# A change to a kernel

A Trainium2 kernel in raw Bass. Each change is traced through the code before it is run; then its result is given, and at the end why.

## The inputs

From the reference program:

~~~python
D_MODEL = 1024
BATCH = 1
SEQ = 256
DEPTH = 1
CHUNK = 64
N_PREV_CHUNKS = 8
HEAD_DIM = 64
N_HEADS_A = 8
REL_CLIP = 128
N_HEADS_B = 8
N_KV_B = 2
N_IDX_HEADS = 8
IDX_DIM = 64
TOPK_MAX = 256
Q_BLOCK = 128
ROPE_THETA = 500000.0
ROT_DIM = HEAD_DIM // 4
D_FF = 2816
EPS = 1e-6
WIDTH_A = N_HEADS_A * HEAD_DIM
WIDTH_B = N_HEADS_B * HEAD_DIM
WIDTH_KV_B = N_KV_B * HEAD_DIM
SPLIT_SIZES = (WIDTH_A, WIDTH_A, WIDTH_A,
               WIDTH_B, WIDTH_KV_B, WIDTH_KV_B,
               N_IDX_HEADS * IDX_DIM, IDX_DIM,
               N_IDX_HEADS,
               D_MODEL, D_MODEL)
D_IN = sum(SPLIT_SIZES)
DEPTH_2 = 4
N_MIXERS = 3
SB_HEADS = 16
SB_HEAD_DIM = D_MODEL // SB_HEADS
SB_Q_BLOCK = 128
CONV_WIDTH = 3
GLA_HEADS = 4
GLA_DK = D_MODEL // 2
GLA_DV = D_MODEL
GLA_DK_HEAD = GLA_DK // GLA_HEADS
GLA_DV_HEAD = GLA_DV // GLA_HEADS
GLA_GATE_RANK = 16
GLA_GATE_NORMALIZER = 16.0
GLA_CHUNK = 64
D_FF_2 = 4 * D_MODEL
RMS_EPS = 1e-6
_drawn_inputs = setup_inputs
def setup_inputs(seed=0):
    out = dict(first_inputs(seed))
    for name, value in second_inputs(seed + 1).items():
        if name != "x":
            out[name + "_2"] = value
    return out
def setup_inputs(seed=0):
    import zlib
    import numpy as np
    out = dict(_drawn_inputs(seed))
    spreads = {}
    factors = {'n3_g': 3.928, 'gla_b_gate_2': 3.127, 'gla_head_norm_2': 6.81}
    for name, (base, spread) in spreads.items():
        noise = np.random.default_rng([zlib.crc32(name.encode()), seed]).standard_normal(out[name].shape)
        drawn = base * np.exp(spread * noise) if base else spread * noise
        out[name] = __import__('jax').numpy.asarray(drawn.astype(out[name].dtype))
    for name, factor in factors.items():
        out[name] = (out[name] * factor).astype(out[name].dtype)
    return out
~~~

## The kernel

This version passes the check below. Parts that the changes do not touch are left out, as marked.

~~~python
from contextlib import ExitStack
import numpy as np
import concourse.bass as bass
from concourse import mybir
F32 = mybir.dt.float32
F32R = mybir.dt.float32r
ALU = mybir.AluOpType
ACT = mybir.ActivationFunctionType
AX_X = mybir.AxisListType.X
P = 128
SEQ = 256
NT = SEQ // P
# ... lines 13 to 32 left out
SPAN = 384
K_ID, K_ONES, K_GT, K_LT, K_LE, K_COS, K_SIN, KCOLS = 0, 128, 256, 384, 512, 576, 608, 640
# ... lines 35 to 105 left out
    for before, s in zip(st, st[1:]):
# ... lines 107 to 131 left out
def build(nc, x_in, w_parts, gains, const_in, bias_line, conv_w, gla_low, gla_up, gla_b, out):
    STAGES, TOTAL = stage_list()
    with ExitStack() as ctx:
# ... lines 135 to 159 left out
        ps = ctx.enter_context(nc.psum_tensor("ps", [P, 8, BANK], F32))
        ident = const[:, K_ID:K_ID + P]
# ... lines 162 to 176 left out
        spare = [arena[:, 4096 + SPAN * i:4096 + SPAN * (i + 1)] for i in range(6)]
        spare += [proj[:, t, 3072 + SPAN * i:3072 + SPAN * (i + 1)] for t in range(NT) for i in range(5)]
        SA, SN, SL, SW = spare[0:4], spare[4:8], spare[8:12], spare[12:16]
# ... lines 180 to 194 left out
        UPDATE_BANKS = (6, 4, 6)
# ... lines 196 to 254 left out
        p_ready = sem("p_ready")
        ptr_ready = sem("ptr_ready")
        pt_ready = sem("pt_ready")
# ... lines 258 to 320 left out
        def _(sp):
# ... lines 322 to 375 left out
        def _(act):
# ... lines 377 to 588 left out
            def mix_ab(s):
                for b in range(0, 9, 2):
                    copy_t(0, b)
                for h in range(8):
# ... lines 593 to 595 left out
                    nc.scalar.activation(REL[h % 2], ps[:, 4 + h % 4, 0:SPAN], ACT.Relu, scale=0.125).then_inc(ix_relu, 1)
# ... lines 597 to 603 left out
                def pt_copy(u):
# ... lines 605 to 607 left out
                    nc.scalar.activation(PTB[u % 4], ps[:, 6 + u % 2, 0:SPAN], ACT.Copy).then_inc(pt_ready, 1)
# ... lines 609 to 621 left out
            def mix_sb(s):
# ... lines 623 to 627 left out
                for u in range(18):
                    if u < 16:
# ... lines 630 to 632 left out
                        step(nc.scalar.activation(SA[u % 4], ps[:, 4 + u % 2, 0:SPAN], ACT.Abs))
# ... lines 634 to 743 left out
        def _(dve):
# ... lines 745 to 952 left out
            def mix_ab(s):
# ... lines 954 to 984 left out
                def negated(u):
# ... lines 986 to 988 left out
                    bank = ps[:, 4 + u % 2, :]
                    if u < 8:
                        nc.vector.scalar_tensor_tensor(out=SC[u % 4][:, 0:256], in0=bank[:, 0:256], scalar=-0.125,
                                                       in1=BIAS[:, u, 255::-1], op0=ALU.mult, op1=ALU.subtract)
                        nc.vector.scalar_tensor_tensor(out=SC[u % 4][:, 256:384], in0=bank[:, 256:384], scalar=-0.125,
                                                       in1=BIAS[:, u, 127::-1], op0=ALU.mult, op1=ALU.subtract
                                                       ).then_inc(biased, 1)
                    else:
                        nc.vector.scalar_tensor_tensor(out=SC[u % 4], in0=bank[:, 0:SPAN], scalar=-0.125, in1=MSK,
# ... lines 998 to 1036 left out
            def mix_sb(s):
# ... lines 1038 to 1041 left out
                for u in range(18):
                    if u < 16:
# ... lines 1044 to 1046 left out
                        z = ps[:, 4 + u % 2, 0:SPAN]
# ... lines 1048 to 1052 left out
                    if 0 <= v < 16:
# ... lines 1054 to 1057 left out
                        nc.vector.tensor_tensor(SW[v % 4], SL[v % 4], ps[:, 6 + v % 2, 0:SPAN], ALU.subtract
# ... lines 1059 to 1142 left out
            def mix_gla(s, turn):
# ... lines 1144 to 1154 left out
                for n in range(3):
# ... lines 1156 to 1158 left out
                    bank = UPDATE_BANKS[n]
                    if n == 0:
                        nc.vector.tensor_copy(STATES[0], ps[:, bank:bank + 2, :].rearrange("p b n -> p (b n)")).then_inc(state_ready, 1)
                    else:
                        dve.wait_ge(gx_ready, 8)
                        for h in range(4):
                            cols = slice(h * 256, (h + 1) * 256)
                            ins = nc.vector.scalar_tensor_tensor(
                                out=STATES[n][:, cols], in0=STATES[n - 1][:, cols], scalar=EL[:, 4 * h + n:4 * h + n + 1],
                                in1=ps[:, bank + h // 2, (h % 2) * 256:(h % 2 + 1) * 256], op0=ALU.mult, op1=ALU.add)
# ... lines 1169 to 1216 left out
                elif kind == "mix_conv":
                    mix_conv(s)
                elif kind == "mix_gla":
                    mix_gla(s, STAGES[index + 1])
        @block.gpsimd
        def _(pool):
            step = Steps(pool, pool_step)
            line = bass.AP(tensor=bias_line.tensor, offset=0, ap=[[1, P], [383, 8], [1, 256]])
            pool.wait_ge(const_sem, 16)
            pool.wait_ge(x_tile_in[1], 16)
            pool.wait_ge(raw_in[1], 16)
            pool.dma_start(BIAS, line).then_inc(bias_sem, 16)
            def squared(s):
                up0 = s["n_up"]
                def square(i):
                    pool.wait_ge(relu_ready, i + (s["n_sq"] + 1))
                    if not isinstance(i, int) or i >= 1:
                        pool.wait_ge(ht_ready, i + up0)
                    nc.gpsimd.tensor_tensor(H[:], R[:], R[:], ALU.mult).then_inc(h_ready, 1)
                pool.wait_ge(act_tile0, s["n_ffn"] + 1)
                nc.gpsimd.tensor_tensor(H[:, 0, :], R[:, 0, :], R[:, 0, :], ALU.mult)
                pool.wait_ge(relu_ready, s["n_sq"] + 1)
                nc.gpsimd.tensor_tensor(H[:, 1, :], R[:, 1, :], R[:, 1, :], ALU.mult).then_inc(h_ready, 1)
                with pool.Fori(1, FF2_ITERS) as i:
                    square(i)
            def mix_ab(s):
                pool.wait_ge(lin_evac, s["n_lin"] - 10 + 3)
                for t in range(NT):
                    v = proj[:, t, 0:ROPE_HEADS * 64].rearrange("p (h e) -> p h e", e=64)
                    cos = const[:, K_COS + 16 * t:K_COS + 16 * t + 16].unsqueeze(1).to_broadcast([P, ROPE_HEADS, 16])
                    step(nc.gpsimd.tensor_tensor(ROPE_A, v[:, :, 0:16], cos, ALU.mult))
                    for half in (0, 8):
                        sin = const[:, K_SIN + 16 * t + half:K_SIN + 16 * t + half + 8].unsqueeze(1).to_broadcast([P, ROPE_HEADS, 8])
                        step(nc.gpsimd.tensor_tensor(ROPE_B[:, :, half:half + 8], v[:, :, 8 - half:16 - half], sin, ALU.mult))
                    nc.gpsimd.tensor_tensor(v[:, :, 0:16], ROPE_A, ROPE_B, ALU.add).then_inc(rope_done, 1)
                    pool.wait_ge(rope_done, t + 1)
                for u in range(16):
                    pool.wait_ge(rden_ready, u + 1)
                    for t, (a, b) in enumerate(((256, 384), (0, 256))):
                        nc.gpsimd.tensor_scalar(SC[u % 4][:, a:b], SC[u % 4][:, a:b], unit_stat[:, 2, u % 4, t:t + 1], None,
                                                ALU.mult).then_inc(p_ready, 1)
            def mix_sb(s):
                u0 = 16 * s["n_sb"]
                causal = const[:, K_LT:K_LT + P].unsqueeze(1).to_broadcast([P, 2, P])
                def diagonal(buf):
                    return buf.rearrange("p (b n) -> p b n", n=P)[:, 0:3:2, :]
                for u in range(18):
                    if u < 16:
                        pool.wait_ge(sp_ready, u0 + u + 1)
                        nc.gpsimd.tensor_tensor(diagonal(SN[u % 4]), diagonal(SN[u % 4]), causal, ALU.mult).then_inc(spm_ready, 1)
                    v = u - 2
                    if v >= 0:
                        pool.wait_ge(w_exp, u0 + v + 1)
                        nc.gpsimd.tensor_tensor(diagonal(SW[v % 4]), diagonal(SW[v % 4]), causal, ALU.mult).then_inc(w_ready, 1)
            def mix_gla(s):
                pool.wait_ge(qk_act, s["n_qka"] + 2)
                pool.wait_ge(qk_dve, s["n_qkd"] + 2)
                pool.wait_ge(gx_ready, 1)
                nc.gpsimd.tensor_tensor(GQI, GQI, GQK[:, 0:1024], ALU.mult).then_inc(qk_pool, 1)
                pool.wait_ge(gx_ready, 7)
                nc.gpsimd.tensor_tensor(GKS, GKS, GQK[:, 1024:2048], ALU.mult).then_inc(qk_pool, 1)
                pool.wait_ge(swish_ready, 1)
                e = proj[:, :, 0:D]
                nc.gpsimd.tensor_tensor(e, e, proj[:, :, 2 * D:3 * D], ALU.mult).then_inc(swish_done, 1)
            for s in STAGES:
                kind = s["kind"]
                if kind == "squared":
                    squared(s)
                elif kind == "mix_ab":
                    mix_ab(s)
                elif kind == "mix_sb":
                    mix_sb(s)
                elif kind == "mix_conv":
                    pool.wait_ge(lin_evac, s["n_lin"] - 2)
                    for t in range(NT):
                        nc.gpsimd.tensor_tensor(proj[:, t, 0:D], proj[:, t, 0:D], proj[:, t, D:2 * D], ALU.mult
                                                ).then_inc(conv_in, 1)
                elif kind == "mix_gla":
                    mix_gla(s)
        @block.tensor
# ... lines 1297 to 1302 stand in the diff
                nc.tensor.matmul(out_ap, a_hi, wh, start=first, stop=False)
                nc.tensor.matmul(out_ap, a_hi, wl, start=False, stop=False)
                return nc.tensor.matmul(out_ap, a_lo, wh, start=False, stop=last)
            def job(banks, slot_ids, n, pairs_of=None):
                for j, s in enumerate(slot_ids):
                    pe.wait_ge(lo_ready[s], n[s] + 1)
                    for kk in range(PANELS):
                        k = j * PANELS + kk
                        if pairs_of is not None and k % 2 == 0:
                            pe.wait_ge(xlo_ready, 4 * (pairs_of["n_xt"] - 1) + k // 2 + 1)
                        for t in range(NT):
                            ins = split_mm(ps[:, banks[t], :], xhi[:, k, t * P:(t + 1) * P], xlo[:, k, t * P:(t + 1) * P],
                                           s, kk, k == 0, k == KT - 1)
                    ins.then_inc(w_used[s], 1)
            def job_by_tile(s, banks, slot_ids, n, acc=False, tile_done=None):
                turn = s.get("turns_here") if slot_ids[0] == 0 else None
# ... lines 1319 to 1324 stand in the diff
                        for kk in range(PANELS):
                            k = j * PANELS + kk
                            if turn is not None and k % 4 == 0:
                                pe.wait_ge(xlo_ready, 4 * (s["n_xt"] - 1) + 2 * t + k // 4 + 1)
                            elif k == 0:
                                pe.wait_ge(xlo_ready, 4 * s["n_xt"])
                            ins = split_mm(ps[:, banks[t], :], xhi[:, k, t * P:(t + 1) * P], xlo[:, k, t * P:(t + 1) * P],
# ... lines 1332 to 1337 stand in the diff
                            ins.then_inc(w_used[q], 1)
                    if acc:
                        ins.then_inc(acc_ready, 1)
                if acc:
                    pe.wait_ge(acc_ready, NT * (s["n_acc"] + 1))
                    pe.sem_inc(w_used[slot_ids[1]], 1)
            def wide(slot_ids, n, a_hi, a_lo, kt, first, last, bank0=0, last_sem=None):
                for j, s in enumerate(slot_ids):
                    pe.wait_ge(lo_ready[s], n[s] + 1)
                    for kk in range(2):
                        k = 2 * j + kk
                        for t in range(NT):
                            for c in range(2):
                                ins = split_mm(ps[:, bank0 + 2 * t + c, :], a_hi(t, k), a_lo(t, k), s, 2 * kk + c,
                                               first and k == 0, last and k == kt - 1)
                    ins.then_inc(w_used[s] if j + 1 < len(slot_ids) or last_sem is None else last_sem, 1)
            def ffn(s, iters, gated):
                dslots = [2] if gated else [2, 3]
                up0 = s["n_up"]
                kt = 2 if gated else 4
                def up(n):
                    job((4, 5), (0, 1), n)
                def down(i, n, first):
                    pe.wait_ge(hlo_ready, i + (up0 + 1))
                    wide(dslots, n, lambda t, k: hhi[:, t, k, :], lambda t, k: hlo[:, t, k, :], kt, first, False)
                def turn(i, last=False):
                    pe.wait_ge(h_ready, i + (up0 + 1))
                    for t in range(NT):
                        for k in range(kt):
                            ins = nc.tensor.transpose(ps[:, 6 + t, k * P:(k + 1) * P], H[:, t, k * P:(k + 1) * P], ident)
                        if last and t == 0:
                            ins.then_inc(ht_tile0, 1)
# ... lines 1370 to 1375 stand in the diff
                down(0, n, True)
                turn(1)
                base = list(slots.n)
                with pe.Fori(2, iters - 1) as i:
                    n = {q: (i - 2) + base[q] for q in ids}
                    up(n)
                    down(i - 1, n, False)
                    turn(i)
                for q in ids:
                    slots.n[q] += iters - 3
                n = {q: slots.take(q) for q in ids}
                up(n)
                down(iters - 2, n, False)
# ... lines 1389 to 1394 stand in the diff
                    else:
                        pe.wait_ge(hlo_ready, up0 + iters)
                    for j, q in enumerate(dslots):
                        if t == 0:
                            pe.wait_ge(lo_ready[q], n[q] + 1)
                        for kk in range(2):
                            k = 2 * j + kk
                            for c in range(2):
                                ins = split_mm(ps[:, 2 * t + c, :], hhi[:, t, k, :], hlo[:, t, k, :], q, 2 * kk + c,
                                               False, k == kt - 1)
                        if t == NT - 1 and j + 1 < len(dslots):
                            ins.then_inc(w_used[q], 1)
                    ins.then_inc(acc_ready, 1)
                pe.wait_ge(acc_ready, NT * (s["n_acc"] + 1))
                pe.sem_inc(w_used[dslots[-1]], 1)
            def lin(s):
                base = s["n_lin"]
                def two(d, n, first):
                    for c in range(2):
                        if not first:
                            pe.wait_ge(lin_evac, d * 2 + (base + c - 1))
                        ids = (0, 1) if c == 0 else (2, 3)
                        if first and c == 0:
                            job_by_tile(s, (4, 5), ids, n)
                        else:
                            job((4 + 2 * c, 5 + 2 * c), ids, n)
                if s["woven"] is not None:
                    mix = s["woven"]
                    aside = conv_aside if mix["kind"] == "mix_conv" else gla_aside
                    for j in range(2 * s["doubles"]):
                        ids = (0, 1) if j % 2 == 0 else (2, 3)
                        n = {q: slots.take(q) for q in ids}
                        if j == 0:
                            job_by_tile(s, (4, 5), ids, n)
                        else:
                            if j >= 2:
                                pe.wait_ge(lin_evac, base + j - 1)
                            job((4 + 2 * (j % 2), 5 + 2 * (j % 2)), ids, n)
                        aside(mix, j)
                    return
                two(0, {q: slots.take(q) for q in range(4)}, True)
                n0 = list(slots.n)
                with pe.Fori(1, s["doubles"]) as d:
                    two(d, {q: (d - 1) + n0[q] for q in range(4)}, False)
                for q in range(4):
                    slots.n[q] += s["doubles"] - 1
            def out_layer(s, before):
                streamed = before in ("mix_conv", "mix_sb")
                first_pairs = 3 if before == "mix_sb" else 1
                if streamed:
                    pe.wait_ge(xlo_ready, 4 * (s["n_xt"] - 1) + first_pairs)
                    job((0, 2), (0, 1), {q: slots.take(q) for q in (0, 1)}, pairs_of=s)
                else:
                    job_by_tile(s, (0, 2), (0, 1), {q: slots.take(q) for q in (0, 1)})
                job_by_tile(s, (1, 3), (2, 3), {q: slots.take(q) for q in (2, 3)}, acc=True)
            def branch(s):
                pe.wait_ge(xlo_ready, 4 * (s["n_xt"] - 1) + 2)
                wide((0, 1), {q: slots.take(q) for q in (0, 1)}, lambda t, k: xhi[:, k, t * P:(t + 1) * P],
                     lambda t, k: xlo[:, k, t * P:(t + 1) * P], 4, True, True, bank0=4, last_sem=br_ready)
                pe.wait_ge(br_ready, 1)
                pe.sem_inc(w_used[1], 1)
                pe.wait_ge(xlo_ready, 4 * s["n_xt"])
                n = {q: slots.take(q) for q in (2, 3)}
                for t in range(NT):
                    for j, q in enumerate((2, 3)):
                        if t == 0:
                            pe.wait_ge(lo_ready[q], n[q] + 1)
                        for kk in range(2):
                            k = 4 + 2 * j + kk
                            for c in range(2):
                                ins = split_mm(ps[:, 2 * t + c, :], xhi[:, k, t * P:(t + 1) * P], xlo[:, k, t * P:(t + 1) * P],
                                               q, 2 * kk + c, k == 4, k == KT - 1)
                        if t == NT - 1 and j == 0:
                            ins.then_inc(w_used[q], 1)
                    ins.then_inc(br_tile, 1)
                pe.wait_ge(br_tile, NT)
                pe.sem_inc(w_used[3], 1)
            def turn_y(s, t):
                for half in range(2):
                    pe.wait_ge(y_ready, 4 * s["y"] + 2 * t + half + 1)
                    for k in range(4):
                        f = (4 * half + k) * P
                        ins = nc.tensor.transpose(ps[:, 2 * t + half, k * P:(k + 1) * P], Y[:, t, f:f + P], ident)
                    ins.then_inc(tr_ready, 1)
            def turn_tiles(s, columns, before=None):
                for b in range(len(columns) // 2):
                    if before is not None:
                        before(b)
                    if b >= 4:
                        if b % 2 == 0:
                            pe.wait_ge(qk_act, s["n_qka"] + (b - 4) // 2 + 1)
                        else:
                            pe.wait_ge(qk_dve, s["n_qkd"] + (b - 4) // 2 + 1)
                    for j in range(2):
                        for t in range(NT):
                            c = columns[2 * b + j]
                            ins = nc.tensor.transpose(ps[:, b % 4, j * 256 + t * P:j * 256 + (t + 1) * P],
                                                      proj[:, t, c:c + P], ident)
                    ins.then_inc(qk_tr, 1)
                nb = len(columns) // 2
                return nb
            def wait_tiles(s, nb):
                pe.wait_ge(qk_act, s["n_qka"] + (nb + 1) // 2)
                pe.wait_ge(qk_dve, s["n_qkd"] + nb // 2)
            def tile_of(i):
                return arena[:, i * 256:(i + 1) * 256]
            def mix_ab(s):
                jobs0 = s["n_lin"] - 10
                columns = [P * j for j in range(10)] + [C_QA + P * j for j in range(8)]
                def before(b):
                    if b == 0:
                        pe.wait_ge(rope_done, NT)
                    if b == 5:
                        pe.wait_ge(lin_evac, jobs0 + 5)
                nb = turn_tiles(s, columns, before)
                wait_tiles(s, nb)
                def scores(bank, q, k, r):
                    qt, kt = tile_of(q)[64 * r:64 * r + 64, :], tile_of(k)[64 * r:64 * r + 64, :]
# ... lines 1513 to 1523 stand in the diff
                            pe.wait_ge(biased, u - 1)
                        if u < 8:
                            ins = scores(4 + u % 2, 10 + u // 2, 14 + u // 2, u % 2)
                        else:
                            ins = scores(4 + u % 2, (u - 8) // 2, 8, u % 2)
# ... lines 1529 to 1543 stand in the diff
                        o = ps[64 * r:64 * r + 64, pair // 2, (pair % 2) * 256:(pair % 2 + 1) * 256]
                        nc.tensor.matmul(o, proj[:, 0, c:c + 64], PTB[v % 4][:, 0:256], start=True, stop=False)
                        nc.tensor.matmul(o[:, 128:256], proj[:, 1, c:c + 64], PTB[v % 4][:, 256:384], start=False, stop=True
                                         ).then_inc(pv_ready, 1)
            def mix_sb(s):
                u0 = 16 * s["n_sb"]
                pe.wait_ge(lin_evac, s["n_lin"] - 2)
# ... lines 1551 to 1556 stand in the diff
                        if u >= 2:
                            pe.wait_ge(lb_ready, u0 + u - 1)
                        r = u % 2
                        q, k = tile_of(u // 2)[64 * r:64 * r + 64, :], tile_of(8 + u // 2)[64 * r:64 * r + 64, :]
# ... lines 1561 to 1566 stand in the diff
                        if v >= 2:
                            pe.wait_ge(arg_ready, u0 + v - 1)
                        bank, n1 = ps[:, 6 + v % 2, :], SN[v % 4]
                        nc.tensor.matmul(bank[:, 256:384], gt, n1[:, 256:384], start=True, stop=True)
                        nc.tensor.matmul(bank[:, 0:256], gt, n1[:, 0:256], start=True, stop=False)
                        nc.tensor.matmul(bank[:, 128:256], ones, n1[:, 256:384], start=False, stop=True).then_inc(suf_ready, 1)
                    v = u - 4
                    if v >= 0:
                        pe.wait_ge(w_ready, u0 + v + 1)
                        pair, r = v // 2, v % 2
                        c = 2 * D + 64 * v
                        o = ps[64 * r:64 * r + 64, pair // 2, (pair % 2) * 256:(pair % 2 + 1) * 256]
                        nc.tensor.matmul(o, proj[:, 0, c:c + 64], SW[v % 4][:, 0:256], start=True, stop=False)
                        nc.tensor.matmul(o[:, 128:256], proj[:, 1, c:c + 64], SW[v % 4][:, 256:384], start=False, stop=True
                                         ).then_inc(sbpv_ready, 1)
            def conv_aside(s, j):
                if j == 4:
                    pe.wait_ge(conv_in, NT)
                    turn_tiles(s, [P * k for k in range(8)])
            def mix_conv(s):
                wait_tiles(s, 4)
                for b in range(4):
                    if b % 2 == 0:
                        pe.wait_ge(lin_evac, s["n_lin"] - 1 + b // 2)
                    for j in range(2):
                        for t in range(NT):
                            c = 2 * D + (2 * b + j) * P
                            ins = nc.tensor.transpose(ps[:, B_BANKS[b], j * 256 + t * P:j * 256 + (t + 1) * P],
                                                      proj[:, t, c:c + P], ident)
                    ins.then_inc(b_turned, 1)
            def gla_aside(s, j):
                if j == 0:
                    pe.wait_ge(wlow_lo_ready, 1)
                    for k in range(KT):
                        nc.tensor.matmul(ps[0:16, 0, 0:SEQ], WLOW_HI[:, k, :], xhi[:, k, :], start=(k == 0), stop=False)
                        nc.tensor.matmul(ps[0:16, 0, 0:SEQ], WLOW_HI[:, k, :], xlo[:, k, :], start=False, stop=False)
                        nc.tensor.matmul(ps[0:16, 0, 0:SEQ], WLOW_LO[:, k, :], xhi[:, k, :], start=False, stop=(k == KT - 1))
                    pe.wait_ge(norm_ready, s["norms"])
                    for t in range(NT):
                        ins = nc.tensor.matmul(ps[0:16, 0, SEQ + t * P:SEQ + (t + 1) * P],
                                               stat[:, RS, ROW_NORM + t:ROW_NORM + t + 1].to_broadcast([P, 16]), ident,
                                               start=True, stop=True)
                    ins.then_inc(low_ready, 1)
                elif j == 1:
                    pe.wait_ge(small_sem, 64)
                    pe.wait_ge(low_scaled, 1)
                    for h in range(4):
                        ins = nc.tensor.matmul(ps[:, 2 + h // 2, (h % 2) * 256:(h % 2 + 1) * 256], wup[:, h * P:(h + 1) * P],
                                               LOW[0:16, :], start=True, stop=True)
                        if h % 2 == 1:
                            ins.then_inc(gate_ps, 1)
                elif j == 2:
                    pe.wait_ge(gz_ready, 1)
                    pe.wait_ge(lin_evac, s["n_lin"] - 4)
                    turn_tiles(s, [P * k for k in range(8)])
            def mix_gla(s):
                pe.wait_ge(qk_scaled, 5)
                pe.wait_ge(lin_evac, s["n_lin"] - 1)
                for h in range(4):
                    for n in range(4):
                        for a in range(4):
                            w, c = 16 * (a + 1), 4 * h + n
# ... lines 1629 to 1634 stand in the diff
                for i in range(8):
                    ins = nc.tensor.transpose(ps[:, 6 + i // 4, (i % 4) * P:(i % 4 + 1) * P], GKS[:, i * P:(i + 1) * P], ident)
                    if i % 4 == 3:
                        ins.then_inc(kn_ps, 1)
                def head(n, h):
                    t, half = n // 2, 64 * (n % 2)
                    return (ps[half:half + 64, 2 * t + h // 2, (h % 2) * 256:(h % 2 + 1) * 256],
                            proj[half:half + 64, t, D + h * 256:D + (h + 1) * 256])
                def update(n):
                    half = 64 * (n % 2)
                    for h in range(4):
                        ins = nc.tensor.matmul(ps[:, UPDATE_BANKS[n] + h // 2, (h % 2) * 256:(h % 2 + 1) * 256],
                                               GKN[half:half + 64, (2 * h + n // 2) * P:(2 * h + n // 2 + 1) * P], head(n, h)[1],
                                               start=True, stop=True)
                    ins.then_inc(upd_ready, 1)
                def within(n):
                    half = 64 * (n % 2)
                    for h in range(4):
                        o, v = head(n, h)
                        nc.tensor.matmul(o, GS[half:half + 64, (2 * h + n // 2) * 64:(2 * h + n // 2 + 1) * 64], v,
                                         start=(h % 2 == 0), stop=(n == 0 and h % 2 == 1))
                def from_state(n):
                    pe.wait_ge(state_ready, n)
                    for h in range(4):
                        ins = nc.tensor.matmul(head(n, h)[0], GQI[:, (4 * h + n) * 64:(4 * h + n + 1) * 64],
# ... lines 1660 to 1665 stand in the diff
                within(0)
                update(1)
                within(1)
                pe.wait_ge(state_ready, 1)
                update(2)
                within(2)
                within(3)
                from_state(1).then_inc(go_ready, 1)
                from_state(2)
                from_state(3).then_inc(go_ready, 1)
            for index, s in enumerate(STAGES):
                kind = s["kind"]
                if kind == "gated":
                    ffn(s, FF1_ITERS, True)
                elif kind == "squared":
                    ffn(s, FF2_ITERS, False)
                elif kind == "lin":
                    lin(s)
                elif kind == "out":
                    out_layer(s, STAGES[index - 1]["kind"])
                elif kind == "branch":
                    branch(s)
                elif kind == "mix_ab":
                    mix_ab(s)
                elif kind == "mix_sb":
                    mix_sb(s)
                elif kind == "mix_conv":
                    mix_conv(s)
                elif kind == "mix_gla":
                    mix_gla(s)
def tall(w, cols):
    n = w.shape[1] // cols
    return w.reshape(2, PANELS, P, n, cols).transpose(3, 0, 2, 1, 4).reshape(n * 2, P, PANELS * cols)
def flat(w):
    return w.reshape(w.shape[0] // 256, 2, P, D).transpose(0, 2, 1, 3).reshape(-1, P, 2 * D)
def kernel(x, n1_g, ffn1_w_in, ffn1_w_out, n2_g, w_in, rel_bias, w_branch_a, w_branch_b, w_out, n3_g,
           ffn2_w_in, ffn2_w_out, nf_g, norm_gains_2, sb_w_qkv_2, sb_w_o_2, conv_w_in_2, conv_w_2,
           conv_w_out_2, gla_w_in_2, gla_w_gate_up_2, gla_b_gate_2, gla_head_norm_2, gla_w_o_2,
           ffn_w_up_2, ffn_w_down_2):
    import concourse.bacc as _bacc
    from concourse.bass_utils import run_bass_kernel_spmd as _run
    def up_ahead(u, d):
        both = np.concatenate([u[1:], d[:-1]], 1).reshape(-1, P, PART)
        return np.concatenate([u[0], both, d[-1]], 0)
    def gated_parts(wi, wo):
        gate, up = wi[:, :FF1], wi[:, FF1:]
        both = np.concatenate([gate.reshape(D, FF1_ITERS, 1, FF1_STEP), up.reshape(D, FF1_ITERS, 1, FF1_STEP)], 2)
        u = tall(both.reshape(D, FF1_ITERS * BANK), BANK).reshape(FF1_ITERS, 2, P, PART)
        return up_ahead(u, flat(wo).reshape(FF1_ITERS, 1, P, PART))
    def squared_parts(wi, wo):
        u = tall(wi, BANK).reshape(FF2_ITERS, 2, P, PART)
        return up_ahead(u, flat(wo).reshape(FF2_ITERS, 2, P, PART))
    w = w_in[0]
    qa, ka, va, qb, kb, vb, qi, ki, wi, ga, gb = np.split(
        w, [512, 1024, 1536, 2048, 2176, 2304, 2816, 2880, 2888, 3912], axis=1)
    qb = qb.reshape(D, 2, 4, 64).transpose(0, 2, 1, 3).reshape(D, 512)
    w_mix = np.concatenate([qb, qi, kb, ki, ki, vb, wi, np.zeros((D, C_QA - C_WI - 8), w.dtype),
                            qa, ka, va, ga, gb], axis=1)
    w_b = w_branch_b[0].reshape(2, 4, 64, D).transpose(1, 0, 2, 3).reshape(512, D)
    parts = [gated_parts(ffn1_w_in[0], ffn1_w_out[0]), tall(w_mix, BANK), flat(w_branch_a[0]), flat(w_b),
             tall(w_out[0], BANK), gated_parts(ffn2_w_in[0], ffn2_w_out[0])]
    mixers = [(sb_w_qkv_2[0], sb_w_o_2[0]), (np.roll(conv_w_in_2[0], -D, axis=1), conv_w_out_2[0]),
              (gla_w_in_2[0][:, :3072], gla_w_o_2[0]), (sb_w_qkv_2[1], sb_w_o_2[1])]
    gain_list = [n1_g[0], n2_g[0], n3_g[0], nf_g]
    for layer in range(DEPTH2):
        wi_l, wo_l = mixers[layer]
        parts += [tall(wi_l, BANK), tall(wo_l, BANK), squared_parts(ffn_w_up_2[layer], ffn_w_down_2[layer])]
        g = norm_gains_2[layer]
        gain_list += [g[0]] + ([gla_head_norm_2[0].reshape(D)] if layer % 3 == 2 else []) + [g[1], g[2], g[3]]
    rel = rel_bias[0]
    arrays = {
        "x": x[0],
        "w_parts": np.concatenate(parts, 0),
        "gains": np.stack(gain_list),
        "const_in": constants(),
        "bias_line": np.concatenate([rel[:, 1:257], np.repeat(rel[:, 256:257], 127, axis=1)], axis=1),
        "conv_w": conv_w_2[0].reshape(3, KT, P).transpose(2, 1, 0),
        "gla_low": gla_w_in_2[0][:, 3072:].reshape(KT, P, 16).transpose(1, 0, 2),
        "gla_up": gla_w_gate_up_2[0],
        "gla_b": gla_b_gate_2[0].reshape(4, P).transpose(1, 0),
# ... lines 1746 to 1756 left out
~~~

## The check

Each version is built for the chip and then run in the instruction-level simulator with its race detector on. The run must end, and the outputs must be finite and agree with the reference within bounds. A version can fail by a data race, a semaphore race, a deadlock, NaN or inf, wrong values, a read of memory that it has not written, or a refusal by the build. The simulator fills memory that was never written with NaN and refuses most reads of bytes that still belong to an earlier tile.

## Change 1, to the kernel above

~~~diff
--- before.py
+++ after.py
@@ -1297,6 +1297,9 @@
         def _(pe):
             slots = Slots()
             pe.wait_ge(const_sem, 16)
+            def keep_clock(bank, n):
+                for _ in range(n):
+                    nc.tensor.transpose(ps[:, bank, SPAN:SPAN + P], ident, ident)
             def split_mm(out_ap, a_hi, a_lo, w_slot, panel, first, last):
                 wh = whi[w_slot][:, panel * BANK:(panel + 1) * BANK]
                 wl = wlo[w_slot][:, panel * BANK:(panel + 1) * BANK]
@@ -1319,6 +1322,7 @@
                 for t in range(NT):
                     if turn is not None and t == 0:
                         turn_y(turn, 0)
+                        keep_clock(6, 9)
                     for j, q in enumerate(slot_ids):
                         if t == 0:
                             pe.wait_ge(lo_ready[q], n[q] + 1)
@@ -1332,6 +1336,7 @@
                                            q, kk, k == 0, k == KT - 1)
                             if turn is not None and t == 0 and k == 5:
                                 turn_y(turn, 1)
+                                keep_clock(6, 4)
                         if tile_done is not None and t == 0 and j == 1:
                             ins.then_inc(tile_done, 1)
                         if t == NT - 1 and not (acc and j == 1):
@@ -1370,6 +1375,7 @@
                     ins.then_inc(ht_ready, 1)
                 ids = [0, 1] + dslots
                 job_by_tile(s, (4, 5), (0, 1), {q: slots.take(q) for q in (0, 1)}, tile_done=up_tile0)
+                keep_clock(6, 16)
                 turn(0)
                 n = {q: slots.take(q) for q in ids}
                 up(n)
@@ -1389,6 +1395,7 @@
                 turn(iters - 1, last=True)
                 dslots = last_down(dslots)
                 n = {q: slots.take(q) for q in dslots}
+                keep_clock(4, 16)
                 for t in range(NT):
                     if t == 0:
                         pe.wait_ge(hlo_tile0, s["n_ffn"] + 1)
@@ -1513,11 +1520,14 @@
                     nc.tensor.matmul(ps[:, bank, 0:256], qt[:, P:2 * P], kt, start=True, stop=True)
                     return nc.tensor.matmul(ps[:, bank, 256:384], qt[:, 0:P], kt[:, 0:P], start=True, stop=True)
                 pe.wait_ge(lin_evac, s["n_lin"])
+                keep_clock(4, 6)
                 for h in range(8):
                     if h >= 4:
                         pe.wait_ge(ix_relu, h - 3)
+                        keep_clock(4 + h % 4, 2)
                     scores(4 + h % 4, 4 + h // 2, 9, h % 2).then_inc(ix_ready, 1)
                 pe.wait_ge(ix_relu, 8)
+                keep_clock(6, 8)
                 for u in range(19):
                     if u < 16:
                         if u >= 2:
@@ -1529,15 +1539,19 @@
                         ins.then_inc(score_ready, 1)
                     v = u - 2
                     if 0 <= v < 16:
-                        pe.wait_ge(p_ready, 2 * v + 2)
+                        bank = 6 + v % 2
                         if v >= 2:
                             pe.wait_ge(pt_ready, v - 1)
-                        bank = 6 + v % 2
+                        keep_clock(bank, 3)
+                        pe.wait_ge(p_ready, 2 * v + 2)
                         nc.tensor.transpose(ps[:, bank, 0:128], SC[v % 4][:, 256:384], ident)
                         nc.tensor.transpose(ps[:, bank, 128:256], SC[v % 4][:, 0:128], ident)
                         nc.tensor.transpose(ps[:, bank, 256:384], SC[v % 4][:, 128:256], ident).then_inc(ptr_ready, 1)
                     v = u - 3
+                    if v < 0:
+                        keep_clock(6 + u % 2, 10)
                     if v >= 0:
+                        keep_clock(6 + (v + 1) % 2, 3)
                         pe.wait_ge(pt_ready, v + 1)
                         c = C_VA + 64 * v if v < 8 else C_VB + 64 * (v % 2)
                         pair, r = v // 2, v % 2
@@ -1551,6 +1565,7 @@
                 nb = turn_tiles(s, [P * j for j in range(16)])
                 wait_tiles(s, nb)
                 pe.wait_ge(lin_evac, s["n_lin"])
+                keep_clock(4, 4)
                 gt, ones = const[:, K_GT:K_GT + P], const[:, K_ONES:K_ONES + P]
                 for u in range(20):
                     if u < 16:
@@ -1561,6 +1576,8 @@
                         nc.tensor.matmul(ps[:, 4 + u % 2, 0:256], k[:, 0:P], q, start=True, stop=True)
                         nc.tensor.matmul(ps[:, 4 + u % 2, 256:384], k[:, P:2 * P], q[:, P:2 * P], start=True, stop=True
                                          ).then_inc(z_ready, 1)
+                        if u < 2:
+                            keep_clock(4 + u % 2, 10)
                     v = u - 2
                     if 0 <= v < 16:
                         pe.wait_ge(spm_ready, u0 + v + 1)
@@ -1629,6 +1646,8 @@
                             half, col = 64 * (n % 2), (2 * h + n // 2) * 64 + 16 * a
                             ins = nc.tensor.matmul(ps[half:half + w, 4, col:col + 16], GK[a][:, c * w:(c + 1) * w],
                                                    GQX[:, c * 64 + 16 * a:c * 64 + 16 * a + 16], start=True, stop=True)
+                        if n % 2 == 2 - 1:
+                            keep_clock(5, 1)
                 ins.then_inc(gs_ready, 1)
                 pe.wait_ge(qk_pool, 2)
                 pe.wait_ge(lin_evac, s["n_lin"])
@@ -1660,6 +1679,7 @@
                                                STATES[n - 1][:, h * 256:(h + 1) * 256], start=False, stop=(h % 2 == 1))
                     return ins
                 wait_tiles(s, 4)
+                keep_clock(5, 10)
                 pe.wait_ge(kn_sb, 2)
                 update(0)
                 pe.wait_ge(gs_sb, 1)
~~~

### Trace

1. The hunks, in order.
 - `keep_clock(bank, n)`: n transposes of `ident` into `ps[:, bank, 384:512]`, no wait, no increment.
 - `job_by_tile`: bank 6, 9 times after `turn_y(turn, 0)`, 4 times after `turn_y(turn, 1)`.
 - `ffn`: bank 6, 16 times before `turn(0)`; bank 4, 16 times after the last turn.
 - `mix_ab`, index part: bank 4 six times; bank `4 + h % 4` twice for h>=4; bank 6 eight times.
 - `mix_ab`, unit loop: the `p_ready` wait moves below the `pt_ready` wait; `keep_clock(bank, 3)` between them; bank `6 + u % 2` ten times for u<3; bank `6 + (v + 1) % 2` three times for v>=0.
 - `mix_sb`: bank 4 four times; bank `4 + u % 2` ten times for u<2, after `z_ready`.
 - `mix_gla`: bank 5 once per odd n, then ten times.

2. Are the operands legal? `ident` is `const[:, 0:128]` in SBUF, loaded before `pe.wait_ge(const_sem, 16)` passes. SPAN is 384, so the output is columns 384 to 511, fp32, 512 bytes at byte 1536 of a 2048-byte bank. It fits exactly.

3. Does a transpose there disturb an open sum? The Trainium skill's PSUM page says `first_mm` clears written-bits over the whole bank. In `job_by_tile` the sum open at k=5 is in `banks[t]`, which is 4 for a linear or ffn stage and 0 for an output layer. Bank 6 is another bank. At the ffn tail the open sums are in banks 0 to 3 and bank 4 is separate. No open group is hit at either place.

4. Readers of bank 6 at the `job_by_tile` sites. After an ffn, bank 6 held tile 0's H transposes. PE passed `hlo_ready` at `up0 + iters` for tile 1 before that stage ended, so they are read. After `mix_gla`, bank 6 held update 2, and `from_state(3)` waits `state_ready` 3. After `branch`, bank 6 holds tile 1's first product (`bank0=4`, t=1, c=0); its reader is in left-out lines, and so is the assignment of `turns_here`. Nothing is decided there.

5. The ffn tail. `turn(iters - 1)` waits `h_ready` for the last step, and H is derived from banks 4 and 5, so the values in bank 4 have been consumed; for the squared form, `square` waits `relu_ready` first. The bank 6 call before `turn(0)` comes before any new H transpose is published.

6. `mix_ab`, index part. `pe.wait_ge(lin_evac, s["n_lin"])` precedes the first call, so all linear banks are evacuated. For h=4 the wait is `ix_relu` 1: ScalarE has finished head 0 in bank 4, the bank written. For h=7 it is `ix_relu` 4, head 3, bank 7. After `ix_relu` 8, all eight reads are over, so bank 6 is free of that reader.

7. Unit loop, the new call before `p_ready`. At v=2 the wait is `pt_ready` 1, so unit 0's copy out of bank 6 is complete; at v=15 it is `pt_ready` 14, unit 13, bank 7. For v=0 and 1 the banks were released by `ix_relu` 8. The swapped waits make no cycle: `pt_ready` v-1 concerns unit v-2, whose transposes PE has already issued, while `p_ready` comes from GpSimd after `rden_ready`. This call is ordered.

8. The call after the hand-over, first trips. At u=0, v=-3 gives bank 6 and at u=1 gives bank 7, with nothing published in either. At u=2 the middle block runs with v=0, bank=6: three transposes, the last with `.then_inc(ptr_ready, 1)`, making it 1. Then v = u-3 = -1, so `keep_clock(6 + u % 2, 10)` writes bank 6. Is there any wait between? None: the next line in that path is the write itself. ScalarE's copy is `nc.scalar.activation(PTB[u % 4], ps[:, 6 + u % 2, 0:SPAN], ACT.Copy)`, for unit 0 bank 6. Ten TensorE writes and that read are in one bank with no semaphore between them.

9. Later trips. At u=3 the middle block publishes v=1 in bank 7 (`ptr_ready` 2). Then v=0 and `keep_clock(6 + (0 + 1) % 2, 3)` writes bank 7, before `pt_ready` 1 is waited for; even that wait concerns unit 0. At u=10, unit 8 is published in bank 6, then v=7 gives bank 6 again. At u=17, unit 15 is published in bank 7, then v=14 gives bank 7. At u=18 nothing new is published, but v=15 gives bank 6, unit 14, and `pt_ready` 15 was waited for at u=17. So u=2 to 17 all write the bank just handed to ScalarE.

10. Do disjoint columns save it? The read covers 0:384 and the write 384:512, with no shared bytes. The PSUM page states that a TensorE write and a ScalarE or VectorE access to one bank and quadrant collide even at different addresses, and that the hardware does not arbitrate. Both cover all 128 partitions. A semaphore could separate them, and steps 8 and 9 find none.

11. `mix_sb`. The bank 4 call follows `lin_evac`. In the loop at u=0, `.then_inc(z_ready, 1)` publishes bank 4, then `keep_clock(4, 10)` writes it. ScalarE's `ACT.Abs` reads `ps[:, 4 + u % 2, 0:SPAN]`, and VectorE's `z` names the same bank. The `lb_ready` wait covers only u>=2. The same fault occurs at u=0 and u=1.

12. `mix_gla`. Bank 5 was last a linear bank; the wait `lin_evac` n_lin-1 covers every job but the last, whose banks are 6 and 7. The small score matmuls fill bank 4 only. `update(0)` uses 6 and 7, and `update(1)` takes 4 and 5 later in PE order. Both calls are ordered.

13. Weighing. No stored value is overwritten and no wait is lost, so a checker looking at bytes alone would report nothing here. The listed check counts a PSUM bank conflict as a race, and `mix_ab` meets it at u=2 and on each trip to u=17; `mix_sb` repeats it. No wait orders these accesses on any schedule. The expected first failure is the unordered TensorE write of bank 6 against ScalarE's copy of unit 0.

Verdict before the run: it fails with a data race (chance of passing: 13 in 100).

### Result

The version failed with a data race.

~~~text
PsumBankConflict: PSUM bank conflict (core 0): Activation READ(ps) and the earlier PE WRITE(ps) both use PSUM bank 6, partitions 0-31, and nothing orders them: the earlier instruction is PE instruction #1522 and engine Activation is only synchronized with PE instructions through #1512.
Prior Instruction I-5854 :  PE Matmult out=[dt.float32@ps_set+3456:[[4096, 128], [1, 128]]] in=[dt.float32@const_set:[[640, 128], [1, 128]], dt.float32@const_set:[[640, 128], [1, 128]]] start_tensor_calc=True stop_tensor_calc=True is_transpose=True tile_size=(128, 128) tile_position=(0, 0) 
Current Instruction I-1065 : ACT Activation wait:S[ptr_ready]>=1 out=[dt.float32@proj_set+6656:[[10240, 128], [1, 384]]] in=[dt.float32@ps_set+3072:[[4096, 128], [1, 384]], 0, 1, 0] func=ActivationFunctionType.Copy  update:S[pt_ready]++1
~~~

## Trying a fix

Step 8 found it: PE #1512 publishes unit 0, and #1522 is the tenth filler after it, at offset 3456 (bank 6, column 384), against the Activation read at 3072. A repair needs released banks, also at the places of steps 9 and 11.

~~~diff
--- before.py
+++ after.py
@@ -1550,8 +1550,8 @@
                     v = u - 3
                     if v < 0:
-                        keep_clock(6 + u % 2, 10)
+                        keep_clock(7, 10)
                     if v >= 0:
-                        keep_clock(6 + (v + 1) % 2, 3)
                         pe.wait_ge(pt_ready, v + 1)
+                        keep_clock(6 + v % 2, 3)
                         c = C_VA + 64 * v if v < 8 else C_VB + 64 * (v % 2)
                         pair, r = v // 2, v % 2
@@ -1578,5 +1578,5 @@
                                          ).then_inc(z_ready, 1)
                         if u < 2:
-                            keep_clock(4 + u % 2, 10)
+                            keep_clock(6 + u % 2, 10)
                     v = u - 2
                     if 0 <= v < 16:
~~~

Bank 7 is unpublished until u=3. Later fillers follow `pt_ready` v+1 and use unit v's bank, which PE refills only afterwards. In `mix_sb`, banks 6 and 7 are free after `lin_evac` until u=2 and u=3. No count changes. The remaining risk is a fault hidden behind this one: the bank 6 filler in `job_by_tile` after `branch`, whose reader is in left-out lines. That weighs moderately. Chance of passing: 80 in 100.

The patched version passed the check.

The run confirms that the three places together are ordered and that the values agree; no run tested one alone, and the patched version was not run on a chip. It cures the fault. It gives up one overlap: in `mix_ab` the three fillers for v>=0 now follow `pt_ready` v+1, so they no longer fill PE's wait for it. The first trips there and in `mix_sb` keep theirs. The printed lines show no other place to mend.

## Why change 1 failed

The rule that decides is the PSUM page's: a TensorE write and another engine's access must be ordered per bank and quadrant, not per byte.

Before the change PE came back to a transpose bank only behind `pt_ready` v-1, and to a score bank of `mix_sb` only behind `lb_ready`.

A chip would be harmed when the accesses overlap: the PSUM page gives `PSUM_COLLISION`, status 1004 and mostly wrong data for the reader (this kernel on a chip: not run).

The trace in hindsight. The forecast before the first run was right. Steps 8 and 10 decided it: the first gave the pair of accesses, the second the bank rule, and the message settles the doubt about disjoint columns. The later trips of step 9 and the second fault of step 11 were not shown by a run, because the simulator stopped first; the patched version has neither. Step 4 left open the reader of bank 6 after `branch`, in left-out lines; the patched version keeps that call and passed.

To carry over. When filler TensorE writes are added to a PSUM bank, check whether a semaphore raised before them has released another engine to read or write that bank in the same quadrants, with no wait for that access between; unused columns do not separate the two.
